# A change to a kernel

A Trainium2 kernel in Tile for eight cores. Each change is traced through the code before it is run; then its result is given, and at the end why.

## The inputs

From the reference program:

~~~python
D_MODEL = 1024
BATCH = 1
SEQ = 256
DEPTH = 1
FOURIER_GROUPS = 4
FOURIER_CH = 128
FOURIER_WIDTH = FOURIER_GROUPS * FOURIER_CH
HEAD_DIM = 64
N_Q_HEADS = 8
N_KV_HEADS = 2
GQA_GROUP = N_Q_HEADS // N_KV_HEADS
ATTN_WIDTH = N_Q_HEADS * HEAD_DIM
KV_WIDTH = N_KV_HEADS * HEAD_DIM
MIX_WIDTH = FOURIER_WIDTH + ATTN_WIDTH
IN_WIDTH = FOURIER_WIDTH + ATTN_WIDTH + 2 * KV_WIDTH
WINDOW = 128
Q_BLOCK = 128
N_BUCKETS = 32
MAX_DISTANCE = 128
N_EXPERTS = 32
TOP_K = 4
D_EXPERT = D_MODEL
SWIGLU_ALPHA = 1.702
SWIGLU_LIMIT = 7.0
EXPERT_BLOCK = 256
NORM_EPS = 1e-5
QK_EPS = 1e-6
kernel_name = "hybrid_fnet_swa_moe_encoder"
_drawn_inputs = setup_float32
def setup_float32(seed: int = 0) -> dict:
    key = jax.random.key(0)
    ks = jax.random.split(key, 20)
    f32 = jnp.float32
    nrm = lambda k, shape, scale: jax.random.normal(k, shape, f32) * scale
    return {
        "x": nrm(ks[0], (BATCH, SEQ, D_MODEL), 1.0),
        "norm1": 1.0 + nrm(ks[1], (DEPTH, D_MODEL), 0.02),
        "w_in": nrm(ks[2], (DEPTH, D_MODEL, IN_WIDTH), D_MODEL ** -0.5),
        "q_norm": 1.0 + nrm(ks[3], (DEPTH, HEAD_DIM), 0.02),
        "k_norm": 1.0 + nrm(ks[4], (DEPTH, HEAD_DIM), 0.02),
        "sinks": nrm(ks[5], (DEPTH, N_Q_HEADS), 0.5),
        "rel_bias": nrm(ks[6], (N_BUCKETS, N_Q_HEADS), 0.3),
        "w_fourier": nrm(ks[7], (DEPTH, FOURIER_GROUPS, FOURIER_CH, FOURIER_CH), FOURIER_CH ** -0.5),
        "g_fourier_out": 1.0 + nrm(ks[8], (DEPTH, FOURIER_WIDTH), 0.02),
        "g_attn_out": 1.0 + nrm(ks[9], (DEPTH, ATTN_WIDTH), 0.02),
        "w_out": nrm(ks[10], (DEPTH, MIX_WIDTH, D_MODEL), MIX_WIDTH ** -0.5),
        "norm2": 1.0 + nrm(ks[11], (DEPTH, D_MODEL), 0.02),
        "w_router": nrm(ks[12], (DEPTH, D_MODEL, N_EXPERTS), D_MODEL ** -0.5),
        "b_router": nrm(ks[13], (DEPTH, N_EXPERTS), 0.01),
        "w_gate_up": nrm(ks[14], (DEPTH, N_EXPERTS, D_MODEL, 2 * D_EXPERT), D_MODEL ** -0.5),
        "b_gate_up": nrm(ks[15], (DEPTH, N_EXPERTS, 2 * D_EXPERT), 0.01),
        "w_down": nrm(ks[16], (DEPTH, N_EXPERTS, D_EXPERT, D_MODEL), D_EXPERT ** -0.5),
        "b_down": nrm(ks[17], (DEPTH, N_EXPERTS, D_MODEL), 0.01),
    }
def setup_float32(seed=0):
    import zlib
    import numpy as np
    out = dict(_drawn_inputs(seed))
    spreads = {}
    factors = {'k_norm': 2.71, 'sinks': 8.0, 'b_gate_up': 8.0, 'b_down': 8.0}
    for name, (base, spread) in spreads.items():
        noise = np.random.default_rng([zlib.crc32(name.encode()), seed]).standard_normal(out[name].shape)
        drawn = base * np.exp(spread * noise) if base else spread * noise
        out[name] = __import__('jax').numpy.asarray(drawn.astype(out[name].dtype))
    for name, factor in factors.items():
        out[name] = (out[name] * factor).astype(out[name].dtype)
    return out
def setup_inputs():
    return {k: jnp.asarray(v).astype(jnp.bfloat16) for k, v in setup_float32(0).items()}
~~~

## The kernel

This version passes the check below.

~~~python
import numpy as np
import ml_dtypes
import math
from contextlib import ExitStack
from concourse import mybir
import concourse.bass as bass
from concourse.kernels.custom_comms.mesh import tile_mesh_allgather_device, tile_mesh_alltoall_device
BF = mybir.dt.bfloat16
F32 = mybir.dt.float32
HF = mybir.dt.float16
U32 = mybir.dt.uint32
ALU = mybir.AluOpType
ACT = mybir.ActivationFunctionType
AX = mybir.AxisListType
G8 = [list(range(8))]
CAP = 64
NB = 32
def input_shard_spec():
    ax = ("core_a", "core_b", "hbm")
    return {
        "w_gate_up": (None, ax, None, None),
        "w_down": (None, ax, None, None),
        "b_gate_up": (None, ax, None),
        "b_down": (None, ax, None),
        "w_fourier": (None, ("core_a", "core_b"), None, "hbm"),
        "rel_bias": (None, ax),
        "sinks": (None, ax),
        "g_fourier_out": (None, ax),
        "g_attn_out": (None, ax),
        "w_out": (None, None, ax),
        "w_router": (None, ax, None),
    }
def _bucket(rel):
    nb = NB // 2
    me = nb // 2
    ret = (rel > 0).astype(np.int32) * nb
    n = np.abs(rel)
    nf = np.maximum(n, 1).astype(np.float32)
    large = me + (np.log(nf / np.float32(me)) / np.float32(math.log(128 / me)) * np.float32(nb - me)).astype(np.int32)
    large = np.minimum(large, nb - 1)
    return ret + np.where(n < me, n, large)
def _consts():
    bf = ml_dtypes.bfloat16
    t = np.arange(256)
    ang = 2 * np.pi * np.outer(t[:128], t) / 256
    p = np.arange(128)
    rel = np.arange(512) - 255
    oh = np.zeros((33, 512))
    oh[_bucket(rel), np.arange(512)] = 1.0
    bad = np.abs(rel) > 128
    oh[:32, bad] = 0.0
    oh[32, bad] = -1e30
    pc = np.zeros((8, 128, 16))
    pc[0, :, 4] = 1.0
    for k in range(8):
        pc[k, :, 0:4] = 4 * k + np.arange(4)
        pc[k, :, 8 + k] = 1.0
    sel = np.zeros((4, 256))
    for e in range(4):
        sel[e, e * 64:(e + 1) * 64] = 1.0
    dft = np.concatenate([np.cos(ang) / 16, -np.sin(ang) / 16], axis=1).astype(np.float16)
    blob = np.concatenate([
        np.eye(128), np.eye(128)[::-1], (p[:, None] < p[None, :]).astype(np.float64),
        np.broadcast_to(np.arange(CAP), (128, CAP)),
    ], axis=1).astype(bf)
    return dft, blob, oh.astype(bf), pc.astype(bf), sel.astype(bf)
def kernel(tc, ins, outs):
    nc = tc.nc
    out = outs[0]
    dft_np, blob_np, oh_np, pc_np, sel_np = _consts()
    dft_d = nc.inline_tensor(dft_np, name="cdft")
    blob_d = nc.inline_tensor(blob_np, name="cblob")
    oh_d = nc.inline_tensor(oh_np, name="conehot")
    pc_d = nc.inline_tensor(pc_np, name="cpercore")
    sel_d = nc.inline_tensor(sel_np, name="csel")
    NBLOB = blob_np.shape[1]
    tsc = nc.dram_tensor("toep", [512], BF)
    V, S_, T, P = nc.vector, nc.scalar, nc.tensor, nc.gpsimd
    ET = mybir.EngineType
    with tc.sbuf_pool(name="w", bufs=8) as wp, tc.sbuf_pool(name="s", bufs=1) as sp, \
            tc.psum_pool(name="ps", bufs=8) as pp, \
            tc.manual_schedule(engines={ET.PE, ET.DVE, ET.Activation, ET.Pool}):
        stack = ExitStack()
        sk0 = sp
        fp = stack.enter_context(tc.sbuf_pool(name="f", bufs=1))
        KEEP = {"blob", "base", "bd", "sel", "vt", "bgu", "onesb", "Sm", "st", "xe", "h2", "pos", "ghl", "cint", "gsl", "mhalf"}
        def tl(shape, dt=BF, name=None):
            return (sp if name in KEEP else fp).tile(shape, dt, name=name)
        def ps(shape, dt=F32, name="ps"):
            return pp.tile(shape, dt, tag="b", name=name)
        pid = nc.sync.partition_id()
        pidg = nc.gpsimd.partition_id()
        xs = tl([128, 2, 1024], name="xs")
        for b in range(2):
            nc.sync.dma_start(out=xs[:, b, :], in_=ins["x"][0, 128 * b:128 * b + 128])
        rb = tl([33, 1], name="rb")
        V.memset(rb[:], 1.0)
        mhalf = tl([128, 8], F32, name="mhalf")
        V.memset(mhalf[:], -0.5)
        warm = tl([128, 1], F32, name="warm")
        S_.activation(warm[:], mhalf[:, 0:1], ACT.Square)
        wo = tl([65, 16, 129], name="wo")
        V.memset(wo[0:64, :, 128:129], 0.0)
        V.memset(wo[64:65, :, :], 0.0)
        V.memset(wo[64:65, :, 128:129], 1.0)
        onesb = tl([128, 128], name="onesb")
        V.memset(onesb[:], 1.0)
        blob = tl([128, NBLOB], name="blob")
        oh = tl([33, 512], name="oh")
        nc.scalar.dma_start(out=rb[0:32, :], in_=ins["rel_bias"][:, :])
        nc.scalar.dma_start(out=oh[:], in_=oh_d[:, :])
        nc.scalar.dma_start(out=blob[:], in_=blob_d[:, :])
        vecs = tl([16, 128], name="vecs")
        nc.gpsimd.dma_start(out=vecs[0:8, :], in_=ins["norm1"][0].rearrange("(k p) -> k p", p=128))
        nc.gpsimd.dma_start(out=vecs[8:16, :], in_=ins["norm2"][0].rearrange("(k p) -> k p", p=128))
        win = tl([128, 8, 320], name="win")
        wsrc = ins["w_in"][0].rearrange("(k p) f -> p k f", p=128)
        nc.sync.dma_start(out=win[:, :, 0:64], in_=wsrc[:, :, bass.ds(pid * 64 + 512, 64)])
        nc.sync.dma_start(out=win[:, :, 64:128], in_=wsrc[:, :, bass.ds((pid // 4) * 64 + 1024, 64)])
        nc.sync.dma_start(out=win[:, :, 128:192], in_=wsrc[:, :, bass.ds((pid // 4) * 64 + 1152, 64)])
        nc.sync.dma_start(out=win[:, :, 192:320], in_=wsrc[:, :, bass.ds((pid // 2) * 128, 128)])
        wf = tl([128, 64], name="wf")
        nc.gpsimd.dma_start(out=wf[:], in_=ins["w_fourier"][0, 0])
        hvb = tl([64, 4], name="hvb")
        for i, nm in enumerate(["q_norm", "k_norm", "g_fourier_out", "g_attn_out"]):
            nc.gpsimd.dma_start(out=hvb[:, i:i + 1], in_=ins[nm][0:1, :].rearrange("a d -> d a"))
        dft = tl([128, 512], HF, name="dft")
        ident = blob[:, 0:128]
        flip = blob[:, 128:256]
        triu = blob[:, 256:384]
        iota = blob[:, 384:384 + CAP]
        CS0 = dft[:, 0:256]
        SS0 = dft[:, 256:512]
        tp_ = ps([1, 512], name="toepp")
        T.matmul(tp_[:], rb[:], oh[:], start=True, stop=True)
        tsb = tl([1, 512], name="tsb")
        V.tensor_copy(tsb[:], tp_[:])
        junk = tl([128, 1024], name="junk")
        junkb = tl([128, 1024], name="junkb")
        ms = tl([128, 2], F32, name="ms")
        S_.activation(junk[:], xs[:, 0, :], ACT.Square, accum_out=ms[:, 0:1])
        V.scalar_tensor_tensor(out=junkb[:], in0=xs[:, 1, :], scalar=1.0, in1=xs[:, 1, :],
                               op0=ALU.mult, op1=ALU.mult, accum_out=ms[:, 1:2])
        nc.scalar.dma_start(out=tsc[:].rearrange("(p f) -> p f", p=1), in_=tsb[:])
        nc.scalar.dma_start(out=dft[:], in_=dft_d[:, :])
        mse = tl([128, 2], F32, name="mse")
        V.tensor_scalar(mse[:], ms[:], 1.0 / 1024, 1e-5, ALU.mult, ALU.add)
        rstd = tl([128, 2], F32, name="rstd")
        P.tensor_tensor(rstd[:], mse[:], mhalf[:, 0:2], ALU.pow)
        vp = ps([128, 16], BF, name="vp")
        T.transpose(vp[:], vecs[:], ident[0:16, 0:16])
        vt = tl([128, 16], F32, name="vt")
        V.tensor_copy(vt[:], vp[:])
        g1, g2 = vt[:, 0:8], vt[:, 8:16]
        identh = tl([128, 128], HF, name="identh")
        V.tensor_copy(identh[:], ident)
        xres = tl([128, 2, 128], name="xres")
        P.tensor_copy(xres[:], xs[:, :, bass.ds(pidg * 128, 128)])
        dg = tl([128, 2, 128], HF, name="dg")
        for b in range(2):
            V.tensor_scalar(dg[:, b, :], ident, rstd[:, b:b + 1], None, ALU.mult)
        sk = tl([128, 1], name="sk")
        nc.gpsimd.dma_start(out=sk[:], in_=ins["sinks"][0:1, :].to_broadcast([128, 1]))
        hk = tl([128, 384], name="hk")
        nc.gpsimd.dma_start(out=hk[:], in_=bass.AP(tsc, 0, [[1, 128], [1, 384]]))
        wr = tl([128, 32], name="wr")
        nc.gpsimd.dma_start(out=wr[:], in_=ins["w_router"][0])
        pcb = tl([128, 16], name="pcb")
        nc.gpsimd.dma_start(out=pcb[:], in_=pc_d[bass.ds(pidg, 1), :, :].rearrange("a p f -> (a p) f"))
        brt = tl([128, 32], name="brt")
        nc.gpsimd.dma_start(out=brt[:], in_=ins["b_router"][0:1, :].to_broadcast([128, 32]))
        brow = tl([32, 256], name="brow")
        nc.gpsimd.dma_start(out=brow[:], in_=ins["b_gate_up"][0].rearrange("e (m f) -> (e m) f", f=256))
        bd = tl([4, 1024], name="bd")
        nc.gpsimd.dma_start(out=bd[:], in_=ins["b_down"][0])
        sel = tl([4, 256], name="sel")
        nc.gpsimd.dma_start(out=sel[:], in_=sel_d[:, :])
        stream = []
        def wload(o, i):
            d = nc.sync.dma_start(out=o, in_=i)
            if len(stream) >= 3:
                tc.add_manual_dep(d.ins, stream[-3].ins.name,
                                  mybir.DependencyInfo(mybir.DependencyClass.Sync, mybir.DependencyReason.DATA),
                                  reason="stream depth")
            stream.append(d)
        wgu, wdn = ins["w_gate_up"], ins["w_down"]
        gut = []
        for e in range(4):
            halves = []
            for h in range(2):
                w = wp.tile([128, 4, 2048], BF, tag="w", name="wgu")
                for q in range(4):
                    wload(w[:, q, :], wgu[0, e, 512 * h + 128 * q:512 * h + 128 * q + 128])
                    if len(stream) == 3:
                        nc.sync.dma_start(out=wo[0:64, :, 0:128], in_=ins["w_out"][0].rearrange("(r p) f -> p r f", p=64))
                halves.append(w)
            gut.append(halves)
        xg = tl([128, 8, 256], HF, name="xg")
        for k2 in range(4):
            pt = ps([128, 2, 256], name="xt")
            for kk in range(2):
                for b in range(2):
                    k = 2 * k2 + kk
                    T.matmul(pt[:, kk, 128 * b:128 * b + 128], xs[:, b, 128 * k:128 * k + 128], dg[:, b, :], start=True, stop=True)
            if k2 % 2 == 0:
                V.tensor_tensor(xg[:, 2 * k2:2 * k2 + 2, :], pt[:],
                                g1[:, 2 * k2:2 * k2 + 2].unsqueeze(2).to_broadcast([128, 2, 256]), ALU.mult)
            else:
                for kk in range(2):
                    S_.mul(xg[:, 2 * k2 + kk, :], pt[:, kk, :], g1[:, 2 * k2 + kk:2 * k2 + kk + 1])
        sqn = tl([128, 2, 2, 64], F32, name="sqn")
        vsb = tl([128, 2, 64], HF, name="vsb")
        rqk = tl([128, 2, 2], F32, name="rqk")
        qn = tl([128, 2, 2, 64], HF, name="qn")
        u0 = tl([128, 128], F32, name="u0")
        usd = tl([128, 2, 128], HF, name="usd")
        zp = []
        for b in range(2):
            z = ps([128, 320], name="z")
            for k in range(8):
                T.matmul(z[:], xg[:, k, 128 * b:128 * b + 128], win[:, k, :], start=(k == 0), stop=(k == 7))
            zp.append(z)
            zqk = z[:, 0:128].rearrange("p (j f) -> p j f", j=2)
            S_.activation(sqn[:, b], zqk, ACT.Square)
            if b == 0:
                S_.copy(u0[:], z[:, 192:320])
            V.tensor_reduce(rqk[:, b], sqn[:, b], AX.X, ALU.add)
            V.tensor_scalar(rqk[:, b], rqk[:, b], 1.0 / 64, 1e-6, ALU.mult, ALU.add)
            P.tensor_tensor(rqk[:, b], rqk[:, b], mhalf[:, 0:2], ALU.pow)
            S_.copy(vsb[:, b], z[:, 128:192])
        abp = ps([128, 2, 64], name="abp")
        T.matmul(abp[:, 0, :], CS0[:, 0:256:2], wf[:], start=True, stop=True)
        T.matmul(abp[:, 1, :], SS0[:, 0:256:2], wf[:], start=True, stop=True)
        V.tensor_tensor(usd[:, 0, :], u0[:], zp[1][:, 192:320], ALU.add)
        V.tensor_tensor(usd[:, 1, :], u0[:], zp[1][:, 192:320], ALU.subtract)
        for b in range(2):
            V.tensor_tensor(qn[:, b], zp[b][:, 0:128].rearrange("p (j f) -> p j f", j=2),
                            rqk[:, b].unsqueeze(2).to_broadcast([128, 2, 64]), ALU.mult)
        zz = ps([128, 2, 256], name="zz")
        for par in range(2):
            T.matmul(zz[:, 0, par:256:2], usd[:, par, :], CS0[:, par:256:2], start=True, stop=True)
            T.matmul(zz[:, 1, par:256:2], usd[:, par, :], SS0[:, par:256:2], start=True, stop=True)
        hv = tl([64, 4], F32, name="hv")
        V.tensor_copy(hv[:], hvb[:])
        gqk = tl([64, 1], F32, name="gqk")
        V.scalar_tensor_tensor(out=gqk[:], in0=hv[:, 0:1], scalar=0.125, in1=hv[:, 1:2], op0=ALU.mult, op1=ALU.mult)
        qkp = ps([64, 2, 256], HF, name="qkp")
        for j in range(2):
            for b in range(2):
                T.transpose(qkp[:, j, 128 * b:128 * b + 128], qn[:, b, j, :], identh[:])
        qk = tl([64, 2, 256], HF, name="qk")
        V.tensor_scalar(qk[:, 0, :], qkp[:, 0, :], gqk[:, 0:1], None, ALU.mult)
        S_.copy(qk[:, 1, :], qkp[:, 1, :])
        ab = tl([128, 2, 64], HF, name="ab")
        SCL = 16.0 / math.sqrt(128.0)
        V.tensor_scalar(ab[:, 0, :], abp[:, 0, :], SCL, None, ALU.mult)
        V.tensor_scalar(ab[:, 1, :], abp[:, 1, :], -SCL, None, ALU.mult)
        scp = ps([128, 2, 256], name="scp")
        for b in range(2):
            T.matmul(scp[:, b, :], flip, hk[:, 128 - 128 * b:384 - 128 * b], start=True, stop=False)
            T.matmul(scp[:, b, :], qk[:, 0, 128 * b:128 * b + 128], qk[:, 1, :], start=False, stop=True)
        zs = tl([128, 2, 256], HF, name="zs")
        S_.copy(zs[:], zz[:])
        ypf = ps([64, 256], name="ypf")
        for i in range(2):
            T.matmul(ypf[:], ab[:, i, :], zs[:, i, :], start=(i == 0), stop=(i == 1))
        mx = tl([128, 2], F32, name="mx")
        V.tensor_reduce(mx[:], scp[:], AX.X, ALU.max)
        nmx = tl([128, 2], F32, name="nmx")
        skf = tl([128, 1], F32, name="skf")
        V.tensor_copy(skf[:], sk[:])
        V.tensor_scalar(nmx[:], mx[:], skf[:, 0:1], -1.0, ALU.max, ALU.mult)
        pe = tl([128, 2, 256], F32, name="pe")
        den = tl([128, 2], F32, name="den")
        esk = tl([128, 2], F32, name="esk")
        for b in range(2):
            S_.activation(pe[:, b, :], scp[:, b, :], ACT.Exp, bias=nmx[:, b:b + 1], accum_out=den[:, b:b + 1])
        S_.activation(esk[:], nmx[:], ACT.Exp, bias=skf[:, 0:1])
        V.tensor_tensor(den[:], den[:], esk[:], ALU.add)
        pay1 = tl([65, 2, 256], HF, name="pay1")
        ysq = tl([64, 2, 256], name="ysq")
        ssf = ps([65, 256], name="ssf")
        ssa = ps([65, 256], name="ssa")
        S_.activation(ysq[:, 0, :], ypf[:], ACT.Square)
        S_.mul(pay1[0:64, 0, :], ypf[:], hv[:, 2:3])
        T.matmul(ssf[64:65, :], onesb[0:64, 0:1], ysq[:, 0, :], start=True, stop=True)
        rden = tl([128, 2], F32, name="rden")
        V.reciprocal(rden[:], den[:])
        ph = tl([128, 2, 256], HF, name="ph")
        for b in range(2):
            V.tensor_scalar(ph[:, b, :], pe[:, b, :], rden[:, b:b + 1], None, ALU.mult)
        V.tensor_scalar(pay1[64:65, 0, :], ssf[64:65, :], 1.0 / 64, None, ALU.mult)
        ptp = ps([128, 2, 256], HF, name="ptp")
        for b in range(2):
            for kb in range(2):
                T.transpose(ptp[:, kb, 128 * b:128 * b + 128], ph[:, b, 128 * kb:128 * kb + 128], identh[:])
        pT = tl([128, 2, 256], HF, name="pT")
        S_.copy(pT[:], ptp[:])
        ypa = ps([64, 256], name="ypa")
        for kb in range(2):
            T.matmul(ypa[:], vsb[:, kb, :], pT[:, kb, :], start=(kb == 0), stop=(kb == 1))
        V.tensor_scalar(pay1[0:64, 1, :], ypa[:], hv[:, 3:4], None, ALU.mult)
        S_.activation(ysq[:, 1, :], ypa[:], ACT.Square)
        T.matmul(ssa[64:65, :], onesb[0:64, 0:1], ysq[:, 1, :], start=True, stop=True)
        V.tensor_scalar(pay1[64:65, 1, :], ssa[64:65, :], 1.0 / 64, None, ALU.mult)
        yall = tl([65, 8, 512], HF, name="yall")
        tile_mesh_allgather_device(tc, yall[:], pay1[:].rearrange("p a b -> p (a b)"), "R p f -> S p R f", replica_groups=G8)
        identf = tl([128, 128], F32, name="identf")
        V.tensor_copy(identf[:], ident)
        pcf = tl([128, 16], F32, name="pcf")
        V.tensor_copy(pcf[:], pcb[:])
        g2own = tl([128, 1], F32, name="g2own")
        jg = tl([128, 8], F32, name="jg")
        V.scalar_tensor_tensor(out=jg[:], in0=g2, scalar=1.0, in1=pcf[:, 8:16], op0=ALU.mult, op1=ALU.mult, accum_out=g2own[:])
        wrg = tl([128, 32], F32, name="wrg")
        V.tensor_scalar(wrg[:], wr[:], g2own[:], None, ALU.mult)
        bgp = ps([128, 2, 32], BF, name="bgp")
        T.transpose(bgp[:, 0, :], brow[:, 0:256:2], ident[0:32, 0:32])
        T.transpose(bgp[:, 1, :], brow[:, 1:256:2], ident[0:32, 0:32])
        bgu = tl([128, 2, 4, 8], F32, name="bgu")
        V.tensor_copy(bgu[:], bgp[:].rearrange("p a (e m) -> p a e m", e=4))
        junk2 = tl([128, 128], name="junk2")
        x2 = tl([128, 2, 128], F32, name="x2")
        pay2 = tl([128, 194], F32, name="pay2")
        p2f = pay2[:, 128:194]
        ops_ = []
        rr = tl([128, 2, 2], F32, name="rr")
        for b in range(2):
            op_ = ps([128, 2, 129], name="op")
            for j in range(2):
                for r in range(8):
                    T.matmul(op_[:, j, :], yall[:, r, 256 * j + 128 * b:256 * j + 128 * b + 128], wo[:, 8 * j + r, :],
                             start=(r == 0), stop=(r == 7))
            V.tensor_scalar(rr[:, b, :], op_[:, :, 128], 1.0 / 8, 1e-5, ALU.mult, ALU.add)
            ops_.append(op_)
        P.tensor_tensor(rr[:], rr[:], mhalf[:, 0:4].rearrange("p (a b) -> p a b", a=2), ALU.pow)
        for b in range(2):
            t1 = tl([128, 128], F32, name="t1%d" % b)
            V.scalar_tensor_tensor(out=t1[:], in0=ops_[b][:, 0, 0:128], scalar=rr[:, b, 0:1], in1=xres[:, b, :], op0=ALU.mult, op1=ALU.add)
            V.scalar_tensor_tensor(out=x2[:, b, :], in0=ops_[b][:, 1, 0:128], scalar=rr[:, b, 1:2], in1=t1[:], op0=ALU.mult, op1=ALU.add)
            S_.activation(junk2[:], x2[:, b, :], ACT.Square, accum_out=p2f[:, 64 + b:65 + b])
        V.tensor_copy(pay2[:, 0:128].bitcast(BF), x2[:].rearrange("p b f -> p (b f)"))
        x2tp = ps([128, 2, 128], name="x2tp")
        for b in range(2):
            T.transpose(x2tp[:, b, :], x2[:, b, :], identf[:])
        x2t = tl([128, 2, 128], F32, name="x2t")
        S_.copy(x2t[:], x2tp[:])
        lgp = ps([128, 2, 32], name="lgp")
        for b in range(2):
            T.matmul(lgp[:, b, :], x2t[:, b, :], wrg[:], start=True, stop=True)
        V.tensor_copy(p2f[:, 0:64], lgp[:].rearrange("p b f -> p (b f)"))
        x2allf = tl([128, 8, 194], F32, name="x2all")
        x2all = x2allf[:, :, 0:128].bitcast(BF)
        tile_mesh_allgather_device(tc, x2allf[:], pay2[:], "R p f -> S p R f", replica_groups=G8)
        lsum = tl([128, 66], F32, name="lsum")
        V.tensor_reduce(lsum[:], x2allf[:, :, 128:194].rearrange("p r f -> p f r"), AX.X, ALU.add)
        rs2 = tl([128, 2], F32, name="rs2")
        V.tensor_scalar(rs2[:], lsum[:, 64:66], 1.0 / 1024, 1e-5, ALU.mult, ALU.add)
        P.tensor_tensor(rs2[:], rs2[:], mhalf[:, 0:2], ALU.pow)
        lg = tl([128, 2, 32], F32, name="lg")
        tv = tl([128, 2, 8], F32, name="tv")
        ti = tl([128, 2, 8], U32, name="ti")
        tif = tl([128, 2, 4], F32, name="tif")
        nv = tl([128, 2], F32, name="nv")
        ge = tl([128, 2, 4], F32, name="ge")
        gs = tl([128, 2], F32, name="gs")
        for b in range(2):
            V.scalar_tensor_tensor(out=lg[:, b, :], in0=lsum[:, 32 * b:32 * b + 32], scalar=rs2[:, b:b + 1], in1=brt[:], op0=ALU.mult, op1=ALU.add)
        for b in range(2):
            V.max(tv[:, b, :], lg[:, b, :])
        V.tensor_scalar(nv[:], tv[:, :, 0], -1.0, None, ALU.mult)
        for b in range(2):
            V.max_index(ti[:, b, :], tv[:, b, :], lg[:, b, :])
        V.tensor_copy(tif[:], ti[:, :, 0:4])
        for b in range(2):
            S_.activation(ge[:, b, :], tv[:, b, 0:4], ACT.Exp, bias=nv[:, b:b + 1], accum_out=gs[:, b:b + 1])
        eq = tl([128, 2, 4, 4], F32, name="eq")
        gq = tl([128, 2, 4, 4], F32, name="gq")
        mk = tl([128, 2, 4], F32, name="mk")
        gt = tl([128, 2, 4], F32, name="gt")
        mkb = tl([128, 2, 4], name="mkb")
        for b in range(2):
            V.tensor_tensor(eq[:, b], tif[:, b, :].unsqueeze(1).to_broadcast([128, 4, 4]),
                            pcf[:, 0:4].unsqueeze(2).to_broadcast([128, 4, 4]), ALU.is_equal)
        V.tensor_reduce(mk[:], eq[:], AX.X, ALU.add)
        V.tensor_copy(mkb[:], mk[:])
        h2 = tl([128, 2, 8, 128], name="h2")
        for b in range(2):
            V.tensor_scalar(h2[:, b], x2all[:, :, 128 * b:128 * b + 128], rs2[:, b:b + 1], None, ALU.mult)
        posp = ps([128, 2, 4], name="posp")
        T.matmul(posp[:, 0, :], triu, mkb[:, 0, :], start=True, stop=True)
        T.matmul(posp[:, 1, :], triu, mkb[:, 1, :], start=True, stop=False)
        T.matmul(posp[:, 1, :], onesb[:], mkb[:, 0, :], start=False, stop=True)
        pos = tl([128, 2, 4], F32, name="pos")
        V.scalar_tensor_tensor(out=pos[:], in0=posp[:], scalar=1.0, in1=mk[:], op0=ALU.add, op1=ALU.mult)
        V.tensor_scalar(pos[:], pos[:], -1.0, None, ALU.add)
        V.reciprocal(gs[:], gs[:])
        Sm = tl([128, 2, 4, CAP], name="Sm")
        for b in range(2):
            V.tensor_tensor(Sm[:, b], iota.unsqueeze(1).to_broadcast([128, 4, CAP]),
                            pos[:, b, :].unsqueeze(2).to_broadcast([128, 4, CAP]), ALU.is_equal)
        ghl = tl([128, 2, 2, 4], name="ghl")
        V.tensor_tensor(ge[:], ge[:], gs[:].unsqueeze(2).to_broadcast([128, 2, 4]), ALU.mult)
        for b in range(2):
            V.tensor_tensor(gq[:, b], eq[:, b], ge[:, b, :].unsqueeze(1).to_broadcast([128, 4, 4]), ALU.mult)
        V.tensor_reduce(gt[:], gq[:], AX.X, ALU.add)
        V.tensor_copy(ghl[:, :, 0, :], gt[:])
        V.tensor_tensor(ghl[:, :, 1, :], gt[:], ghl[:, :, 0, :], ALU.subtract)
        xe = tl([128, 8, 256], name="xe")
        for k2 in range(4):
            gp = ps([128, 2, 256], name="gp")
            for kk in range(2):
                for b in range(2):
                    T.matmul(gp[:, kk, :], h2[:, b, 2 * k2 + kk, :], Sm[:, b].rearrange("p e s -> p (e s)"),
                             start=(b == 0), stop=(b == 1))
            V.tensor_tensor(xe[:, 2 * k2:2 * k2 + 2, :], gp[:],
                            g2[:, 2 * k2:2 * k2 + 2].unsqueeze(2).to_broadcast([128, 2, 256]), ALU.mult)
        base = tl([128, 2, 1024], name="base")
        for b in range(2):
            S_.mul(base[:, b, :].rearrange("p (r f) -> p r f", r=8), x2all[:, :, 128 * b:128 * b + 128], pcf[:, 4:5])
        m32 = tl([128, 2, 32], name="m32")
        for b in range(2):
            V.tensor_tensor(m32[:, b, :], lg[:, b, :], tv[:, b, 3:4].to_broadcast([128, 32]), ALU.is_ge)
        cntp = ps([1, 32], name="cntp")
        for b in range(2):
            T.matmul(cntp[:], onesb[:, 0:1], m32[:, b, :], start=(b == 0), stop=(b == 1))
        cmax = tl([1, 1], F32, name="cmax")
        V.tensor_reduce(cmax[:], cntp[:], AX.X, ALU.max)
        cint = tl([1, 1], mybir.dt.int32, name="cint")
        V.tensor_copy(cint[:], cmax[:])
        gsl = tl([128, 2], F32, name="gsl")
        stp = ps([128, 2, 2, 128], BF, name="stp")
        for q in range(2):
            gsp = ps([128, 2, 4], name="gsp")
            for b in range(2):
                T.matmul(gsp[:], Sm[:, b, 2 * q:2 * q + 2, :], ghl[:, b], start=(b == 0), stop=(b == 1))
                T.transpose(stp[:, q, b, :], Sm[:, b, 2 * q:2 * q + 2, :].rearrange("p e s -> p (e s)"), ident)
            gsb = tl([128, 2, 4], F32, name="gsb%d" % q)
            V.tensor_copy(gsb[:], gsp[:])
            for a in range(2):
                V.tensor_tensor(gsl[64 * a:64 * a + 64, q:q + 1], gsb[64 * a:64 * a + 64, 0, 2 * q + a:2 * q + a + 1],
                                gsb[64 * a:64 * a + 64, 1, 2 * q + a:2 * q + a + 1], ALU.add)
        st = tl([128, 2, 2, 128], name="st")
        S_.copy(st[:], stp[:])
        stack.close()
        fp = stack.enter_context(tc.sbuf_pool(name="m", bufs=1, reuse_waits="tile"))
        PART = [fp.tile([128, 8, 64], BF, name="part%d" % c) for c in range(4)]
        RCV = [fp.tile([128, 8, 64], BF, name="rcv%d" % c) for c in range(4)]
        REDB = [fp.tile([128, 64], BF, name="redb%d" % c) for c in range(4)]
        FIN = [fp.tile([128, 8, 64], BF, name="fin%d" % c) for c in range(4)]
        wdt = []
        for c in range(4):
            w = wp.tile([128, 8, 4, 256], BF, tag="w", name="wd")
            for e in range(4):
                src = wdn[0, e, :, 256 * c:256 * c + 256].rearrange("(k p) f -> p k f", p=128)
                if c == 3 and e == 3:
                    wload(w[:, 0:4, e, :], src[:, 0:4])
                    wload(w[:, 4:8, e, :], src[:, 4:8])
                else:
                    wload(w[:, :, e, :], src)
            wdt.append(w)
        def body():
            acts = []
            for e in range(4):
                gps = ps([128, 8, CAP], name="gps")
                ups = ps([128, 8, CAP], name="ups")
                for j, pt in ((0, gps), (1, ups)):
                    for m in range(8):
                        for k in range(8):
                            T.matmul(pt[:, m, :], gut[e][k // 4][:, k % 4, 256 * m + j:256 * m + 256:2],
                                     xe[:, k, CAP * e:CAP * e + CAP], start=(k == 0), stop=(k == 7))
                gg = tl([128, 8, CAP], F32, name="gg")
                V.tensor_tensor(gg[:], gps[:], bgu[:, 0, e, :].unsqueeze(2).to_broadcast([128, 8, CAP]), ALU.add)
                V.tensor_scalar(gg[:], gg[:], 7.0, None, ALU.min)
                sg = tl([128, 8, CAP], F32, name="sg")
                S_.activation(sg[:], gg[:], ACT.Sigmoid, scale=1.702)
                uu = tl([128, 8, CAP], F32, name="uu")
                V.tensor_tensor(uu[:], ups[:], bgu[:, 1, e, :].unsqueeze(2).to_broadcast([128, 8, CAP]), ALU.add)
                V.tensor_scalar(uu[:], uu[:], 7.0, -7.0, ALU.min, ALU.max)
                V.scalar_tensor_tensor(out=uu[:], in0=uu[:], scalar=1.0, in1=gg[:], op0=ALU.add, op1=ALU.mult)
                at = fp.tile([128, 8, CAP], BF, name="act%d" % e)
                V.tensor_tensor(at[:], uu[:], sg[:], ALU.mult)
                acts.append(at)
            def reduce_gather(cc, c):
                cc.wait_inc(cc.sems[2 * c], inc[c], acquire=[RCV[c][:]])
                with nc.allow_low_precision(reason="eight terms, fp32 in the engine"):
                    V.tensor_reduce(REDB[c][:], RCV[c][:].rearrange("p r f -> p f r"), AX.X, ALU.add)
                ginc[c] = cc.remote_dma_broadcast_einops(FIN[c][:], REDB[c][:], remote_sem=cc.sems[2 * c + 1], repeat="R p f -> S p R f")
            def finish_chunk(cc, c, eng):
                cc.wait_inc(cc.sems[2 * c + 1], ginc[c], acquire=[FIN[c][:]])
                eng.dma_start(out=out[0].rearrange("(b p) d -> p b d", p=128)[:, :, 256 * c:256 * c + 256],
                              in_=FIN[c][:].rearrange("p (b q) f -> p b (q f)", b=2))
            inc, ginc = {}, {}
            crowd = []
            with tc.collective(replica_groups=G8, shared_outs=[t[:] for t in RCV + FIN], sems=8) as cc:
                cps, pend = {}, []
                def combine():
                    c, q, ys = pend.pop(0)
                    cp = cps[c]
                    for b in range(2):
                        T.matmul(cp[b], st[:, q, b, :], ys[:], start=False, stop=(q == 1 and (b == 1 or c == 3)))
                    if q == 0:
                        return
                    part = PART[c]
                    if c < 3:
                        S_.copy(part[:].rearrange("p (b q) f -> p b (q f)", b=2), cp[2])
                    else:
                        S_.copy(part[:, 0:4].rearrange("p a f -> p (a f)"), cp[0])
                        V.tensor_copy(part[:, 4:8].rearrange("p a f -> p (a f)"), cp[1])
                    inc[c] = cc.remote_dma_broadcast_einops(RCV[c][:], part[:], remote_sem=cc.sems[2 * c], rearrange="R p S f -> S p R f")
                for c in range(4):
                    w = wdt[c]
                    if c == 3:
                        crowd.append(nc.values_load(cint[0:1, 0:1], engines=(ET.PE, ET.DVE, ET.Activation, ET.Pool),
                                                    skip_runtime_bounds_check_because="only compared with a constant"))
                    for q in range(2):
                        yps = ps([128, 256], name="yps")
                        es = (2 * q, 2 * q + 1)
                        for a, e in enumerate(es):
                            T.matmul(yps[64 * a:64 * a + 64, :], sel[:, 64 * e:64 * e + 64], bd[:, 256 * c:256 * c + 256], start=True, stop=False)
                        order = [(k, a) for k in range(8) for a in range(2)]
                        if c == 3 and q == 1:
                            order = [(k, a) for a in range(2) for k in range(8)]
                        for n_, (k, a) in enumerate(order):
                            if n_ == 8 and pend:
                                combine()
                            T.matmul(yps[64 * a:64 * a + 64, :], acts[es[a]][:, k, :], w[:, k, es[a], :], start=False, stop=(k == 7))
                        if q == 0:
                            if c < 3:
                                cp = ps([128, 2, 256], name="cp")
                                cps[c] = (cp[:, 0, :], cp[:, 1, :], cp[:])
                                T.matmul(cp[:], ident, base[:, :, 256 * c:256 * c + 256], start=True, stop=False)
                            else:
                                cps[c] = [ps([128, 256], name="cp")[:] for b in range(2)]
                                for b in range(2):
                                    T.matmul(cps[c][b], ident, base[:, b, 256 * c:256 * c + 256], start=True, stop=False)
                        ys = fp.tile([128, 256], BF, tag="ys%d%d" % (q, c % 2), name="ys")
                        V.tensor_scalar(ys[:], yps[:], gsl[:, q:q + 1], None, ALU.mult)
                        pend.append((c, q, ys))
                        if q == 1 and c > 0 and c < 3:
                            reduce_gather(cc, c - 1)
                            if c > 1:
                                finish_chunk(cc, c - 2, nc.scalar)
                        if c == 3 and q == 0:
                            reduce_gather(cc, 2)
                            finish_chunk(cc, 1, nc.scalar)
                combine()
                finish_chunk(cc, 2, nc.sync)
                reduce_gather(cc, 3)
                finish_chunk(cc, 3, nc.sync)
            NX = 256 - CAP
            NR = NX // CAP
            def crowded():
                with tc.sbuf_pool(name="x", bufs=1) as xp, tc.sbuf_pool(name="xw", bufs=1) as xwp:
                    iox = xp.tile([128, NX], BF, name="iox")
                    for r in range(NR):
                        V.tensor_scalar(iox[:, CAP * r:CAP * r + CAP], iota, float(CAP * (r + 1)), None, ALU.add)
                    for e in range(4):
                        so = xp.tile([128, 2, NX], BF, tag="so", name="so")
                        for b in range(2):
                            V.tensor_tensor(so[:, b, :], iox[:], pos[:, b, e:e + 1].to_broadcast([128, NX]), ALU.is_equal)
                        xo = xp.tile([128, 8, NX], BF, tag="xo", name="xo")
                        for k2 in range(4):
                            gp = ps([128, 2, NX], name="gpx")
                            for kk in range(2):
                                for b in range(2):
                                    T.matmul(gp[:, kk, :], h2[:, b, 2 * k2 + kk, :], so[:, b, :], start=(b == 0), stop=(b == 1))
                            V.tensor_tensor(xo[:, 2 * k2:2 * k2 + 2, :], gp[:],
                                            g2[:, 2 * k2:2 * k2 + 2].unsqueeze(2).to_broadcast([128, 2, NX]), ALU.mult)
                        go = xp.tile([64, NR], F32, tag="go", name="go")
                        sto = xp.tile([64, NR, 2, 128], BF, tag="sto", name="sto")
                        for r in range(NR):
                            gsp = ps([64, 2], name="gspx")
                            stp = ps([64, 2, 128], BF, name="stpx")
                            for b in range(2):
                                T.matmul(gsp[:], so[:, b, CAP * r:CAP * r + CAP], ghl[:, b, :, e], start=(b == 0), stop=(b == 1))
                            for b in range(2):
                                T.transpose(stp[:, b, :], so[:, b, CAP * r:CAP * r + CAP], ident)
                            V.tensor_reduce(go[:, r:r + 1], gsp[:], AX.X, ALU.add)
                            S_.copy(sto[:, r], stp[:])
                        ao = xp.tile([128, 8, NX], BF, tag="ao", name="ao")
                        for m2 in range(4):
                            w = xwp.tile([128, 8, 512], BF, tag="w", name="wx")
                            nc.gpsimd.dma_start(out=w[:], in_=wgu[0, e, :, 512 * m2:512 * m2 + 512].rearrange("(k p) f -> p k f", p=128))
                            gps = ps([128, 2, NX], name="gpsx")
                            ups = ps([128, 2, NX], name="upsx")
                            for j, pt in ((0, gps), (1, ups)):
                                for mm in range(2):
                                    for k in range(8):
                                        T.matmul(pt[:, mm, :], w[:, k, 256 * mm + j:256 * mm + 256:2], xo[:, k, :], start=(k == 0), stop=(k == 7))
                            gg = xp.tile([128, 2, NX], F32, tag="gg", name="ggx")
                            V.tensor_tensor(gg[:], gps[:], bgu[:, 0, e, 2 * m2:2 * m2 + 2].unsqueeze(2).to_broadcast([128, 2, NX]), ALU.add)
                            V.tensor_scalar(gg[:], gg[:], 7.0, None, ALU.min)
                            sg = xp.tile([128, 2, NX], F32, tag="sg", name="sgx")
                            S_.activation(sg[:], gg[:], ACT.Sigmoid, scale=1.702)
                            uu = xp.tile([128, 2, NX], F32, tag="uu", name="uux")
                            V.tensor_tensor(uu[:], ups[:], bgu[:, 1, e, 2 * m2:2 * m2 + 2].unsqueeze(2).to_broadcast([128, 2, NX]), ALU.add)
                            V.tensor_scalar(uu[:], uu[:], 7.0, -7.0, ALU.min, ALU.max)
                            V.scalar_tensor_tensor(out=uu[:], in0=uu[:], scalar=1.0, in1=gg[:], op0=ALU.add, op1=ALU.mult)
                            V.tensor_tensor(ao[:, 2 * m2:2 * m2 + 2, :], uu[:], sg[:], ALU.mult)
                        for c in range(4):
                            w = xwp.tile([128, 8, 512], BF, tag="w", name="wx")
                            nc.gpsimd.dma_start(out=w[:, :, 0:256], in_=wdn[0, e, :, 256 * c:256 * c + 256].rearrange("(k p) f -> p k f", p=128))
                            yo = xp.tile([64, NR, 256], BF, tag="yo", name="yo")
                            for r in range(NR):
                                yps = ps([64, 256], name="ypsx")
                                for k in range(8):
                                    T.matmul(yps[:], ao[:, k, CAP * r:CAP * r + CAP], w[:, k, 0:256], start=(k == 0), stop=False)
                                T.matmul(yps[:], sel[:, 64 * e:64 * e + 64], bd[:, 256 * c:256 * c + 256], start=False, stop=True)
                                S_.mul(yo[:, r, :], yps[:], go[:, r:r + 1])
                            cp = ps([128, 2, 256], name="cpx")
                            for b in range(2):
                                for r in range(NR):
                                    T.matmul(cp[:, b, :], sto[:, r, b, :], yo[:, r, :], start=(r == 0), stop=(r == NR - 1))
                            pv = PART[c][:].rearrange("p (b q) f -> p b (q f)", b=2)
                            V.tensor_tensor(pv, pv, cp[:], ALU.add)
                    with tc.collective(replica_groups=G8, shared_outs=[t[:] for t in RCV + FIN], sems=8) as cc:
                        for c in range(4):
                            inc[c] = cc.remote_dma_broadcast_einops(RCV[c][:], PART[c][:], remote_sem=cc.sems[2 * c], rearrange="R p S f -> S p R f")
                            reduce_gather(cc, c)
                            finish_chunk(cc, c, nc.gpsimd)
            with tc.If(crowd[0] > CAP, preferred_fallthrough_block=False):
                crowded()
        body()
        stack.close()
~~~

## The check

Each version is built for the chip and then run in the instruction-level simulator with its race detector on. The run must end, and the outputs must be finite and agree with the reference within bounds. A version can fail by a data race, a semaphore race, a deadlock, NaN or inf, wrong values, a read of memory that it has not written, or a refusal by the build. The simulator fills memory that was never written with NaN and refuses most reads of bytes that still belong to an earlier tile. Tile gives a tile its slot at its first write; tiles of one tag take their slots in the order in which the code first writes them, while other ready work may be reordered; a deadlock over slots is found when the kernel is built.

## Change 1, to the kernel above

~~~diff
--- before.py
+++ after.py
@@ -83,7 +83,7 @@
         stack = ExitStack()
         sk0 = sp
         fp = stack.enter_context(tc.sbuf_pool(name="f", bufs=1))
-        KEEP = {"blob", "base", "bd", "sel", "vt", "bgu", "onesb", "Sm", "st", "xe", "h2", "pos", "ghl", "cint", "gsl", "mhalf"}
+        KEEP = {"blob", "base", "bd", "sel", "vt", "bgu", "onesb", "Sm", "st", "xe", "h2", "pos", "ghl", "cint", "gsl", "mhalf", "m32", "cmax", "gsb0", "gsb1"}
         def tl(shape, dt=BF, name=None):
             return (sp if name in KEEP else fp).tile(shape, dt, name=name)
         def ps(shape, dt=F32, name="ps"):
@@ -176,10 +176,10 @@
         sel = tl([4, 256], name="sel")
         nc.gpsimd.dma_start(out=sel[:], in_=sel_d[:, :])
         stream = []
-        def wload(o, i):
+        def wload(o, i, deep=3):
             d = nc.sync.dma_start(out=o, in_=i)
-            if len(stream) >= 3:
-                tc.add_manual_dep(d.ins, stream[-3].ins.name,
+            if len(stream) >= deep:
+                tc.add_manual_dep(d.ins, stream[-deep].ins.name,
                                   mybir.DependencyInfo(mybir.DependencyClass.Sync, mybir.DependencyReason.DATA),
                                   reason="stream depth")
             stream.append(d)
@@ -406,6 +406,9 @@
         V.tensor_reduce(gt[:], gq[:], AX.X, ALU.add)
         V.tensor_copy(ghl[:, :, 0, :], gt[:])
         V.tensor_tensor(ghl[:, :, 1, :], gt[:], ghl[:, :, 0, :], ALU.subtract)
+        base = tl([128, 2, 1024], name="base")
+        for b in range(2):
+            S_.mul(base[:, b, :].rearrange("p (r f) -> p r f", r=8), x2all[:, :, 128 * b:128 * b + 128], pcf[:, 4:5])
         xe = tl([128, 8, 256], name="xe")
         for k2 in range(4):
             gp = ps([128, 2, 256], name="gp")
@@ -413,35 +416,15 @@
                 for b in range(2):
                     T.matmul(gp[:, kk, :], h2[:, b, 2 * k2 + kk, :], Sm[:, b].rearrange("p e s -> p (e s)"),
                              start=(b == 0), stop=(b == 1))
-            V.tensor_tensor(xe[:, 2 * k2:2 * k2 + 2, :], gp[:],
-                            g2[:, 2 * k2:2 * k2 + 2].unsqueeze(2).to_broadcast([128, 2, 256]), ALU.mult)
-        base = tl([128, 2, 1024], name="base")
-        for b in range(2):
-            S_.mul(base[:, b, :].rearrange("p (r f) -> p r f", r=8), x2all[:, :, 128 * b:128 * b + 128], pcf[:, 4:5])
+            if k2 % 2 == 0:
+                V.tensor_tensor(xe[:, 2 * k2:2 * k2 + 2, :], gp[:],
+                                g2[:, 2 * k2:2 * k2 + 2].unsqueeze(2).to_broadcast([128, 2, 256]), ALU.mult)
+            else:
+                for kk in range(2):
+                    S_.mul(xe[:, 2 * k2 + kk, :], gp[:, kk, :], g2[:, 2 * k2 + kk:2 * k2 + kk + 1])
         m32 = tl([128, 2, 32], name="m32")
         for b in range(2):
             V.tensor_tensor(m32[:, b, :], lg[:, b, :], tv[:, b, 3:4].to_broadcast([128, 32]), ALU.is_ge)
-        cntp = ps([1, 32], name="cntp")
-        for b in range(2):
-            T.matmul(cntp[:], onesb[:, 0:1], m32[:, b, :], start=(b == 0), stop=(b == 1))
-        cmax = tl([1, 1], F32, name="cmax")
-        V.tensor_reduce(cmax[:], cntp[:], AX.X, ALU.max)
-        cint = tl([1, 1], mybir.dt.int32, name="cint")
-        V.tensor_copy(cint[:], cmax[:])
-        gsl = tl([128, 2], F32, name="gsl")
-        stp = ps([128, 2, 2, 128], BF, name="stp")
-        for q in range(2):
-            gsp = ps([128, 2, 4], name="gsp")
-            for b in range(2):
-                T.matmul(gsp[:], Sm[:, b, 2 * q:2 * q + 2, :], ghl[:, b], start=(b == 0), stop=(b == 1))
-                T.transpose(stp[:, q, b, :], Sm[:, b, 2 * q:2 * q + 2, :].rearrange("p e s -> p (e s)"), ident)
-            gsb = tl([128, 2, 4], F32, name="gsb%d" % q)
-            V.tensor_copy(gsb[:], gsp[:])
-            for a in range(2):
-                V.tensor_tensor(gsl[64 * a:64 * a + 64, q:q + 1], gsb[64 * a:64 * a + 64, 0, 2 * q + a:2 * q + a + 1],
-                                gsb[64 * a:64 * a + 64, 1, 2 * q + a:2 * q + a + 1], ALU.add)
-        st = tl([128, 2, 2, 128], name="st")
-        S_.copy(st[:], stp[:])
         stack.close()
         fp = stack.enter_context(tc.sbuf_pool(name="m", bufs=1, reuse_waits="tile"))
         PART = [fp.tile([128, 8, 64], BF, name="part%d" % c) for c in range(4)]
@@ -455,10 +438,34 @@
                 src = wdn[0, e, :, 256 * c:256 * c + 256].rearrange("(k p) f -> p k f", p=128)
                 if c == 3 and e == 3:
                     wload(w[:, 0:4, e, :], src[:, 0:4])
-                    wload(w[:, 4:8, e, :], src[:, 4:8])
+                    wload(w[:, 4:6, e, :], src[:, 4:6], 4)
+                    wload(w[:, 6:8, e, :], src[:, 6:8], 4)
                 else:
                     wload(w[:, :, e, :], src)
             wdt.append(w)
+        def slots():
+            cntp = ps([1, 32], name="cntp")
+            for b in range(2):
+                T.matmul(cntp[:], onesb[:, 0:1], m32[:, b, :], start=(b == 0), stop=(b == 1))
+            cmax = tl([1, 1], F32, name="cmax")
+            V.tensor_reduce(cmax[:], cntp[:], AX.X, ALU.max)
+            cint = tl([1, 1], mybir.dt.int32, name="cint")
+            V.tensor_copy(cint[:], cmax[:])
+            gsl = tl([128, 2], F32, name="gsl")
+            stp = ps([128, 2, 2, 128], BF, name="stp")
+            for q in range(2):
+                gsp = ps([128, 2, 4], name="gsp")
+                for b in range(2):
+                    T.matmul(gsp[:], Sm[:, b, 2 * q:2 * q + 2, :], ghl[:, b], start=(b == 0), stop=(b == 1))
+                    T.transpose(stp[:, q, b, :], Sm[:, b, 2 * q:2 * q + 2, :].rearrange("p e s -> p (e s)"), ident)
+                gsb = tl([128, 2, 4], F32, name="gsb%d" % q)
+                V.tensor_copy(gsb[:], gsp[:])
+                for a in range(2):
+                    V.tensor_tensor(gsl[64 * a:64 * a + 64, q:q + 1], gsb[64 * a:64 * a + 64, 0, 2 * q + a:2 * q + a + 1],
+                                    gsb[64 * a:64 * a + 64, 1, 2 * q + a:2 * q + a + 1], ALU.add)
+            st = tl([128, 2, 2, 128], name="st")
+            S_.copy(st[:], stp[:])
+            return cint, gsl, st
         def body():
             acts = []
             for e in range(4):
@@ -481,6 +488,8 @@
                 at = fp.tile([128, 8, CAP], BF, name="act%d" % e)
                 V.tensor_tensor(at[:], uu[:], sg[:], ALU.mult)
                 acts.append(at)
+                if e == 0:
+                    cint, gsl, st = slots()
             def reduce_gather(cc, c):
                 cc.wait_inc(cc.sems[2 * c], inc[c], acquire=[RCV[c][:]])
                 with nc.allow_low_precision(reason="eight terms, fp32 in the engine"):
@@ -507,7 +516,8 @@
                     else:
                         S_.copy(part[:, 0:4].rearrange("p a f -> p (a f)"), cp[0])
                         V.tensor_copy(part[:, 4:8].rearrange("p a f -> p (a f)"), cp[1])
-                    inc[c] = cc.remote_dma_broadcast_einops(RCV[c][:], part[:], remote_sem=cc.sems[2 * c], rearrange="R p S f -> S p R f")
+                    for i in {2: (0, 1, 2), 3: (3,)}.get(c, ()):
+                        inc[i] = cc.remote_dma_broadcast_einops(RCV[i][:], PART[i][:], remote_sem=cc.sems[2 * i], rearrange="R p S f -> S p R f")
                 for c in range(4):
                     w = wdt[c]
                     if c == 3:
@@ -535,18 +545,19 @@
                                 for b in range(2):
                                     T.matmul(cps[c][b], ident, base[:, b, 256 * c:256 * c + 256], start=True, stop=False)
                         ys = fp.tile([128, 256], BF, tag="ys%d%d" % (q, c % 2), name="ys")
-                        V.tensor_scalar(ys[:], yps[:], gsl[:, q:q + 1], None, ALU.mult)
+                        if c == 3 and q == 1:
+                            S_.mul(ys[:], yps[:], gsl[:, q:q + 1])
+                        else:
+                            V.tensor_scalar(ys[:], yps[:], gsl[:, q:q + 1], None, ALU.mult)
                         pend.append((c, q, ys))
-                        if q == 1 and c > 0 and c < 3:
-                            reduce_gather(cc, c - 1)
-                            if c > 1:
-                                finish_chunk(cc, c - 2, nc.scalar)
-                        if c == 3 and q == 0:
-                            reduce_gather(cc, 2)
-                            finish_chunk(cc, 1, nc.scalar)
+                reduce_gather(cc, 0)
+                reduce_gather(cc, 1)
                 combine()
-                finish_chunk(cc, 2, nc.sync)
+                reduce_gather(cc, 2)
+                finish_chunk(cc, 0, nc.sync)
+                finish_chunk(cc, 1, nc.scalar)
                 reduce_gather(cc, 3)
+                finish_chunk(cc, 2, nc.scalar)
                 finish_chunk(cc, 3, nc.sync)
             NX = 256 - CAP
             NR = NX // CAP
~~~

### Trace

1. The diff in order.
   - KEEP gains `m32`, `cmax`, `gsb0` and `gsb1`, which move from pool "f" to pool "s".
   - `wload` gains `deep`; the last w_down half becomes two quarters with depth 4.
   - `base` moves above `xe`, and half of the `xe` writes go to the scalar engine.
   - The count, `gsl` and `st` code becomes `slots()`, called in `body` after expert 0.
   - `combine` sends chunks 0, 1 and 2 together, then chunk 3.
   - The last `ys` goes to `S_.mul`, and the reduces and finishes move after the loop.

2. Do names resolve in `slots()`? `cint, gsl, st = slots()` runs at e == 0, before anything uses them. These become locals of `body`. `combine` reads `st` by closure; `values_load(cint[0:1, 0:1]...)` and the `ys` lines read the others in `body` itself. `crowded` assigns its own `stp` and `gsp` and reads `sel`, `bd`, `pos` and `ghl`, which stay at kernel level. No name is read before it is bound.

3. Does `slots()` read memory of the closed pool "f"? `fp` now names pool "m". The operands are `onesb`, `m32`, `Sm`, `ghl` and `ident` (a view of `blob`). All five are in KEEP, so they sit in "s", which stays open. `m32` itself reads `lg` and `tv` from "f", and that happens before `stack.close()`. The tiles made in `slots()` are `cmax`, `cint`, `gsl`, `gsb0`, `gsb1` and `st`, all in KEEP. Every one is written before it is read: `cmax` by the reduce, `gsl` as two halves of 64 partitions for q = 0 and 1, and `st` by `S_.copy(st[:], stp[:])`, whose source gets all four (q, b) blocks. Nothing touches freed bytes.

4. Space. While "f" is open, "w" takes 8 × 16384 = 131072 bytes. The "s" tiles are `base` 4096, `xe` 4096, `h2` 4096, `bd` 2048, `Sm` 1024, `st` 1024, `blob` 896, `sel` 512, `bgu` 256, `onesb` 256, `vt` 64 and small ones, about 18.5 kB. The "f" tiles come to about 60 kB (`yall` 8192, `x2all` 6208, `win` 5120, `wo` 4128, `xs` 4096, `xg` 4096 and the rest). The sum is near 210 kB against about 212,800 bytes, so the margin is only about 3 kB. The change moves `m32` (128 bytes), `cmax` and two `gsb` from "f" to "s", which adds nothing while both exist. Later, "m" holds about 25 kB and the crowded pools about 23 kB; with "w" and "s" that is under 200 kB. The four moved tiles add less than 300 bytes there.

5. Can "s" accept tiles after "m" is open? The passing code already makes `base` and `st` in "s" after "f" was opened above it, so its size is not frozen when the upper pool opens. The allocator lines are not printed; on what shows, this is the same pattern.

6. `base` and `xe`. `base` reads `x2all` and `pcf`, both written earlier. For k2 = 1 and 3, `S_.mul(xe[:, 2 * k2 + kk, :], gp[:, kk, :], g2[...])` reads a [128, 256] fp32 PSUM slice with a [128, 1] fp32 scale and writes bf16 to SBUF. The Trainium skill's PSUM page lets ScalarE read PSUM. k2 = 0 writes columns 0–1, k2 = 1 writes 2–3, k2 = 2 writes 4–5 and k2 = 3 writes 6–7, so all eight are covered. The two engines read different `gp` tiles, hence different banks. This is legal.

7. PSUM slots in `body`. The eight-slot order is gps0, ups0, cntp, stp, gsp, gsp, gps1, ups1, and then gps2 wants gps0's slot. On PE the expert 0 matmuls come first, then the small ones, then expert 1. On DVE the expert 0 chain precedes the `cmax` and `gsb` reads; on ACT the expert 0 sigmoid precedes the `st` copy. None needs a later instruction of expert 1, so each slot frees in order. In the loop, chunk 3 holds at most cp2, two cp3 tiles and two yps, which is five. No slot cycle forms.

8. The weight stream. `w[:, 4:6, e, :]` and `src[:, 4:6]` are both [128, 2, 256], and 6:8 matches too; 0:4, 4:6 and 6:8 cover k = 0..7. At depth 4 the first quarter depends on `stream[-4]`, and more than forty loads precede it. The looser depth changes only how many are in flight, and the destinations are disjoint. The Trainium skill's DMA page warns against two flights sharing one semaphore, but waits here are Tile's to assign.

9. Is any `inc` read before it is set? The pops run as follows.
   - c = 0, q = 1 pops (0,0); c = 1, q = 0 pops (0,1), which fills PART[0] with no send.
   - c = 2, q = 0 pops (1,1), filling PART[1].
   - c = 3, q = 0 pops (2,1), filling PART[2], and the dict gives (0, 1, 2): three sends.
   - c = 3, q = 1 pops (3,0) and returns at q == 0.
   - After the loop one entry, (3,1), remains. `reduce_gather` 0 and 1 find `inc[0]` and `inc[1]`; the final `combine` sets `inc[3]` before `reduce_gather(cc, 3)`.

   Each `ginc` is set before its `finish_chunk`. Sends still use sems 0, 2, 4, 6 and gathers 1, 3, 5, 7, each once, so no two increments share a wait.

10. Could cores wait on each other? DVE's reduce of chunk 0 waits for all eight cores' first send. Each core's send depends on work up to `combine` (2,1), before any `cc.wait_inc` of this collective. The reduces of 0 and 1 precede DVE's half of PART[3], but they need only chunks 0–1. The third send needs that half, and only `reduce_gather(cc, 3)` waits for it. FIN[0] and FIN[1] need gathers already issued everywhere. Even with every wait on one in-order queue, the dependencies point backwards.

11. The last `ys`. `S_.mul(ys[:], yps[:], gsl[:, q:q + 1])` reads PSUM with a per-partition fp32 scale. Its slot "ys11" was last read by `combine` (1,1) during c = 2. On ACT it precedes the PART[3] copy and the scalar-queue output DMAs, so a late FIN cannot hold it. No value changes beyond engine rounding.

12. Do the outputs come out complete? `finish_chunk` still runs for 0, 1, 2 and 3, writing disjoint 256-column ranges. In the crowded branch PART is updated after the first sends, as tracked accesses, and that branch makes its own collective.

13. Forecast. No step leads to a failure. The riskiest access is `slots()` reading tiles after "f" is closed, closed by the extended KEEP line. Next is the batched send, closed by `{2: (0, 1, 2), 3: (3,)}` preceding every reduce. What remains is the unprinted collective helper under three back-to-back sends. A pass is expected.

Verdict before the run: it passes the check (chance of passing: 83 in 100).

### Result

The version passed the check.

## Why change 1 passed

A near version failed with a data race:

~~~text
concourse.bass_interp.WorkerRaceCondition: Worker process crashed during simulation: 1 (exit code 1), 2 (exit code 1), 3 (exit code 1), 4 (exit code 1), 5 (exit code 1), 7 (exit code 1), 8 (exit code 1)
Worker 1 raised bass_rust.RaceCondition: Multi-core race on part0_574: prior op issued by core 0, current op issued by core 5 (detected on core 0)
READ(part0_574) without proper synchronization with prior op WRITE(part0_574) which is core 0 Activation instruction #38, but this READ is only synchronized with core 0 Activation instructions through #28.
[cut]
~~~

From that version to this one (the hunks that bear on the fault; 5 others are left out):

~~~diff
--- before.py
+++ after.py
@@ -414,36 +417,17 @@
                     T.matmul(gp[:, kk, :], h2[:, b, 2 * k2 + kk, :], Sm[:, b].rearrange("p e s -> p (e s)"),
                              start=(b == 0), stop=(b == 1))
-            V.tensor_tensor(xe[:, 2 * k2:2 * k2 + 2, :], gp[:],
-                            g2[:, 2 * k2:2 * k2 + 2].unsqueeze(2).to_broadcast([128, 2, 256]), ALU.mult)
-        base = tl([128, 2, 1024], name="base")
-        for b in range(2):
-            S_.mul(base[:, b, :].rearrange("p (r f) -> p r f", r=8), x2all[:, :, 128 * b:128 * b + 128], pcf[:, 4:5])
+            if k2 % 2 == 0:
+                V.tensor_tensor(xe[:, 2 * k2:2 * k2 + 2, :], gp[:],
+                                g2[:, 2 * k2:2 * k2 + 2].unsqueeze(2).to_broadcast([128, 2, 256]), ALU.mult)
+            else:
+                for kk in range(2):
+                    S_.mul(xe[:, 2 * k2 + kk, :], gp[:, kk, :], g2[:, 2 * k2 + kk:2 * k2 + kk + 1])
         m32 = tl([128, 2, 32], name="m32")
         for b in range(2):
             V.tensor_tensor(m32[:, b, :], lg[:, b, :], tv[:, b, 3:4].to_broadcast([128, 32]), ALU.is_ge)
-        cntp = ps([1, 32], name="cntp")
-        for b in range(2):
-            T.matmul(cntp[:], onesb[:, 0:1], m32[:, b, :], start=(b == 0), stop=(b == 1))
-        cmax = tl([1, 1], F32, name="cmax")
-        V.tensor_reduce(cmax[:], cntp[:], AX.X, ALU.max)
-        cint = tl([1, 1], mybir.dt.int32, name="cint")
-        V.tensor_copy(cint[:], cmax[:])
-        gsl = tl([128, 2], F32, name="gsl")
-        stp = ps([128, 2, 2, 128], BF, name="stp")
-        for q in range(2):
-            gsp = ps([128, 2, 4], name="gsp")
-            for b in range(2):
-                T.matmul(gsp[:], Sm[:, b, 2 * q:2 * q + 2, :], ghl[:, b], start=(b == 0), stop=(b == 1))
-                T.transpose(stp[:, q, b, :], Sm[:, b, 2 * q:2 * q + 2, :].rearrange("p e s -> p (e s)"), ident)
-            gsb = tl([128, 2, 4], F32, name="gsb%d" % q)
-            V.tensor_copy(gsb[:], gsp[:])
-            for a in range(2):
-                V.tensor_tensor(gsl[64 * a:64 * a + 64, q:q + 1], gsb[64 * a:64 * a + 64, 0, 2 * q + a:2 * q + a + 1],
-                                gsb[64 * a:64 * a + 64, 1, 2 * q + a:2 * q + a + 1], ALU.add)
-        st = tl([128, 2, 2, 128], name="st")
-        S_.copy(st[:], stp[:])
         stack.close()
         fp = stack.enter_context(tc.sbuf_pool(name="m", bufs=1, reuse_waits="tile"))
         PART = [fp.tile([128, 8, 64], BF, name="part%d" % c) for c in range(4)]
+        RCV = [fp.tile([128, 8, 64], BF, name="rcv%d" % c) for c in range(4)]
         REDB = [fp.tile([128, 64], BF, name="redb%d" % c) for c in range(4)]
         FIN = [fp.tile([128, 8, 64], BF, name="fin%d" % c) for c in range(4)]
@@ -481,6 +489,10 @@
                 V.tensor_tensor(at[:], uu[:], sg[:], ALU.mult)
                 acts.append(at)
+                if e == 0:
+                    cint, gsl, st = slots()
             def reduce_gather(cc, c):
-                cc.wait_inc(cc.sems[2 * c], inc[c], acquire=[REDB[c][:]], acquire_for_writing=[PART[c][:]])
+                cc.wait_inc(cc.sems[2 * c], inc[c], acquire=[RCV[c][:]])
+                with nc.allow_low_precision(reason="eight terms, fp32 in the engine"):
+                    V.tensor_reduce(REDB[c][:], RCV[c][:].rearrange("p r f -> p f r"), AX.X, ALU.add)
                 ginc[c] = cc.remote_dma_broadcast_einops(FIN[c][:], REDB[c][:], remote_sem=cc.sems[2 * c + 1], repeat="R p f -> S p R f")
             def finish_chunk(cc, c, eng):
@@ -490,5 +502,5 @@
             inc, ginc = {}, {}
             crowd = []
-            with tc.collective(replica_groups=G8, shared_outs=[t[:] for t in REDB + FIN], shared_ins=[t[:] for t in PART], sems=8) as cc:
+            with tc.collective(replica_groups=G8, shared_outs=[t[:] for t in RCV + FIN], sems=8) as cc:
                 cps, pend = {}, []
                 def combine():
@@ -505,5 +517,6 @@
                         S_.copy(part[:, 0:4].rearrange("p a f -> p (a f)"), cp[0])
                         V.tensor_copy(part[:, 4:8].rearrange("p a f -> p (a f)"), cp[1])
-                    inc[c] = cc.remote_dma_broadcast_einops(REDB[c][:], part[:], remote_sem=cc.sems[2 * c], reduce="R p S f -> S p f", op=ALU.add)
+                    for i in {2: (0, 1, 2), 3: (3,)}.get(c, ()):
+                        inc[i] = cc.remote_dma_broadcast_einops(RCV[i][:], PART[i][:], remote_sem=cc.sems[2 * i], rearrange="R p S f -> S p R f")
                 for c in range(4):
                     w = wdt[c]
@@ -612,7 +626,7 @@
                             pv = PART[c][:].rearrange("p (b q) f -> p b (q f)", b=2)
                             V.tensor_tensor(pv, pv, cp[:], ALU.add)
-                    with tc.collective(replica_groups=G8, shared_outs=[t[:] for t in REDB + FIN], shared_ins=[t[:] for t in PART], sems=8) as cc:
+                    with tc.collective(replica_groups=G8, shared_outs=[t[:] for t in RCV + FIN], sems=8) as cc:
                         for c in range(4):
-                            inc[c] = cc.remote_dma_broadcast_einops(REDB[c][:], PART[c][:], remote_sem=cc.sems[2 * c], reduce="R p S f -> S p f", op=ALU.add)
+                            inc[c] = cc.remote_dma_broadcast_einops(RCV[c][:], PART[c][:], remote_sem=cc.sems[2 * c], rearrange="R p S f -> S p R f")
                             reduce_gather(cc, c)
                             finish_chunk(cc, c, nc.gpsimd)
~~~

The riskiest place is the exchange of `PART`: the change holds the sends of chunks 0 and 1 back until that of chunk 2 and moves the reduces of chunks 0 to 2 past the loop, where that of chunk 3 already was.

It holds because each exchange is a push. `rearrange="R p S f -> S p R f"` makes each core read its own `PART`, so the local write by `S_.copy(part[:]...` comes before the send by this core's own dependency tracking. Each sender adds 2 to every receiver's semaphore, 16 in all. `acquire=[RCV[c][:]]` makes the later `V.tensor_reduce` wait for that count; `cc.wait_inc` itself holds no engine.

The near version instead had `reduce="R p S f -> S p f", op=ALU.add`. That is a pull: core 5 reads core 0's `part0`. The message names the pair: the read was ordered only after Activation instructions through #28, while the write is #38. Its `acquire_for_writing=[PART[c][:]]` protects only this core's later rewriting of the source and tells no peer that the source is filled.

The deciding rule, that `reduce=` reads the peers' sources, is a settled fact about the tools; the message confirms it. The run shows the detector's finding, not what a chip would do.

The trace in hindsight. The forecast was right. Steps 9 and 10 came nearest, but neither contrasts a push with a remote read, and step 13 names `slots()` as the riskiest.

Step 7 is false in its slot order, "cntp, stp, gsp, gsp". A tile gets its slot at its first write, and `T.matmul(gsp[:]...` comes before the first `T.transpose(stp[:, q, b, :]...`, so the order is cntp, gsp, stp, gsp. The step's conclusion does not turn on it.

Step 9 is false: "no two increments share a wait". Eight senders add 2 each, so 16 counts meet each wait.

Step 10 is false: "The third send needs that half". The fourth send, chunk 3, needs it.

Step 13 is false: "preceding every reduce". Chunk 3's send comes after `reduce_gather(cc, 0)` and `reduce_gather(cc, 1)`.

Step 5 rested on unprinted allocator lines: the old code made no "s" tile after "m" opened, so it was not the same pattern. Build and run settle that, and the back-to-back sends.

To carry over. When the form of a cross-core exchange or the place of its sends changes, ask which core reads the source: a push is ordered after its own core's write by local dependencies, while a `reduce=` pull needs something that orders the peer's write before the read.
